# A change to a kernel

A Trainium2 kernel in raw Bass. Each change is traced through the code before it is run; then its result is given, and at the end why.

## The inputs

From the reference program:

~~~python
D_MODEL = 1024
BATCH = 1
SEQ = 256
DEPTH = 2
GRID_W = 64
CTX_LEN = 256
N_MIXERS = 2
N_ATTN_LAYERS = (DEPTH + N_MIXERS - 1) // N_MIXERS
N_RET_LAYERS = DEPTH // N_MIXERS
HEAD_DIM = 64
N_HEADS = D_MODEL // HEAD_DIM
N_KV_HEADS = N_HEADS // 4
GQA_GROUP = N_HEADS // N_KV_HEADS
WINDOW = 128
ATTN_BLOCK = 128
ATTN_PROJ = (N_HEADS + 2 * N_KV_HEADS) * HEAD_DIM
RET_HEADS = D_MODEL // 256
RET_QK_DIM = D_MODEL // RET_HEADS
RET_V_DIM = 2 * D_MODEL // RET_HEADS
RET_VWIDTH = 2 * D_MODEL
RET_CHUNK = 128
RET_PROJ = 2 * D_MODEL + 2 * RET_VWIDTH
D_FF = -(-8 * D_MODEL // (3 * 256)) * 256
ROPE_BASE = 10000.0
EPS = 1e-6
NEG_INF = -1e30
CHUNK = 64
WIN_CHUNKS = WINDOW // CHUNK
BAND = (WIN_CHUNKS + 1) * CHUNK
ATTN_WIDTH = D_MODEL // 2
N_Q_HEADS = ATTN_WIDTH // HEAD_DIM
N_KV_HEADS_2 = N_Q_HEADS // 4
KV_WIDTH = N_KV_HEADS_2 * HEAD_DIM
LRU_WIDTH = D_MODEL
LRU_BLOCKS = 16
LRU_BLOCK = LRU_WIDTH // LRU_BLOCKS
CONV_WIDTH = 4
LRU_C = 8.0
N_MEM = 256
def setup_inputs(seed=0):
    out = dict(first_inputs(seed))
    for name, value in second_inputs(seed + 1).items():
        if name != "x":
            out[name + "_2"] = value
    return out
def setup_inputs(seed=0):
    import zlib
    import numpy as np
    out = dict(_drawn_inputs(seed))
    spreads = {}
    factors = {'norm1_g': 6.348,
     'norm2_g': 5.336,
     'attn_q_norm': 8.0,
     'attn_k_norm': 8.0,
     'attn_sink': 8.0,
     'ret_gn_g': 8.0,
     'gate_bias_2': 3.754,
     'attn_sinks_2': 200.0,
     'lru_ba_2': 64.0,
     'lru_bx_2': 200.0,
     'mem_norm_2': 8.0,
     'ffn1_norm_2': 8.0,
     'w_attn_out_2': 12.498,
     'conv_w_2': 7.709,
     'conv_b_2': 64.0,
     'lru_wa_2': 8.0,
     'lru_wx_2': 24.435,
     'lru_lambda_2': 8.0,
     'ffn2_norm_2': 8.0,
     'w_lru_out_2': 2.852}
    for name, (base, spread) in spreads.items():
        noise = np.random.default_rng([zlib.crc32(name.encode()), seed]).standard_normal(out[name].shape)
        drawn = base * np.exp(spread * noise) if base else spread * noise
        out[name] = jnp.asarray(drawn.astype(out[name].dtype))
    for name, factor in factors.items():
        out[name] = (out[name] * factor).astype(out[name].dtype)
    return out
~~~

## The kernel

This version passes the check below. Parts that the changes do not touch are left out, as marked.

~~~python
from contextlib import ExitStack
import numpy as np
import concourse.bass as bass
from concourse import mybir
F32 = mybir.dt.float32
F32R = mybir.dt.float32r
ALU = mybir.AluOpType
ACT = mybir.ActivationFunctionType
P = 128
D = 1024
DC = D // P
S = 256
FF = 2816
FC = FF // P
COLS = 256
# ... lines 16 to 65 left out
class Job:
# ... lines 67 to 80 left out
    def done(self, l=None):
        return self.taken(l, self.iters - 1, self.per - 1)
# ... lines 83 to 93 left out
SECOND = ["gua", "dna", "memk", "memv", "xr", "yr", "q", "kvlru", "gates", "cq", "lru_out", "attn_out",
          "mem_out", "w_out", "gub", "dnb"]
def plan():
    two = lambda n: columns(DC, n)
    jobs = {
# ... lines 99 to 102 left out
        "gates": two(3 * D), "kvlru": Job([4, 4, 2, 2], [1, 1, 2, 2, 3, 3], 1), "q": two(512), "cq": two(512),
# ... lines 104 to 155 left out
def build(nc, a, out, const_at):
    J = JOBS
    st = ExitStack()
    with st:
        def sb(name, shape, dt=F32, on=st):
            return on.enter_context(nc.sbuf_tensor(name, shape, dt))
        def sem(name):
            return st.enter_context(nc.semaphore(name))
# ... lines 164 to 221 left out
        (gates, gy, XR, XC, R, GI, k_d, v_2, km, vm, probs2, probs_t2, bias2) = arena(
            ("gates", [P, 24, S], F32), ("gy", [P, DC, S], F32), ("XR", [P, DC, S + 4], F32), ("XC", [P, DC, S], F32),
            ("R", [P, DC, S], F32), ("GI", [P, DC, S], F32), ("k_d", [P, 2, S], F32),
            ("v_2", [P, 2, P], F32), ("km", [P, MH, S], F32), ("vm", [P, 2, 512], F32), ("probs2", [P, 4, S], F32),
            ("probs_t2", [P, 2, 2, S], F32), ("bias2", [P, 2, 2 * S], F32))
# ... lines 227 to 239 left out
        acc = st.enter_context(nc.psum_tensor("acc", [P, 2, 2, 512], F32))
        wk = st.enter_context(nc.psum_tensor("wk", [P, 4, 512], F32))
        sc_ps = [wk[:, 0], wk[:, 1]]
        pt_ps = [wk[:, 2], acc[:, 0, 1]]
        o_ps = [wk[:, 3], acc[:, 1, 1]]
        ro_ps = [[wk[:, 2], wk[:, 3]], [acc[:, 1, 0], acc[:, 1, 1]]]
        ry_ps = [[acc[:, 0, 0], acc[:, 0, 1]]] * (RH - 1) + [[wk[:, 0], wk[:, 1]]]
# ... lines 247 to 249 left out
        units_used = sem("units_used")
        acc_free = sem("acc_free")
# ... lines 252 to 272 left out
        swp_ok, rot_ok, rope_ok = sem("swp_ok"), sem("rot_ok"), sem("rope_ok")
        dx_in, dx_e, dc_e, d_ok, rs_ok, rp_ok, ro_ok = [sem(k) for k in ("dx_in", "dx_e", "dc_e", "d_ok", "rs_ok", "rp_ok", "ro_ok")]
        dx_a, bn_ok, mv_ok, gs_ok, gr_ok, y_ok, yt_ok, z_ok, zh_ok, z_done = [sem(k) for k in (
            "dx_a", "bn_ok", "mv_ok", "gs_ok", "gr_ok", "y_ok", "yt_ok", "z_ok", "zh_ok", "z_done")]
        sums_ok = sem("sums_ok")
        cur_ok, conv_ok, xch_ok, xc_ok, zero_ok = [sem(k) for k in ("cur_ok", "conv_ok", "xch_ok", "xc_ok", "zero_ok")]
        e2_ok, cl_ok, mu_ok, gx_ok, b_ok, scan_ok, lru_ok, lruh_ok, lru_done = [sem(k) for k in (
            "e2_ok", "cl_ok", "mu_ok", "gx_ok", "b_ok", "scan_ok", "lru_ok", "lruh_ok", "lru_done")]
        vt_ok, v2_ok, bias_ok = sem("vt_ok"), sem("v2_ok"), sem("bias_ok")
        sum2_ok, mg_ok, mgh_ok, mg_done = [sem(k) for k in ("sum2_ok", "mg_ok", "mgh_ok", "mg_done")]
        soft_ok, pad_ok, z_part = [sem(k) for k in ("soft_ok", "pad_ok", "z_part")]
        fin_t, stored = sem("fin_t"), sem("stored")
        fin_ok = [sem("fin_ok_0"), sem("fin_ok_1")]
        def const(name):
            o, n = const_at[name]
            return a["shape_constants"][:, o:o + n]
        def chunks(w, k0, nk):
            return w[k0 * P:(k0 + nk) * P, :].rearrange("(k p) n -> p k n", p=P)
        def groups_first():
            gs = []
            for h in range(HEADS):
                for ctx in range(2):
                    half = slice(64 * (h % 2), 64 * (h % 2) + 64)
                    keys = slice(S, 2 * S) if ctx else slice(0, 2 * S)
                    tiles = range(2, 4) if ctx else range(4)
                    gs.append(dict(
                        q=[qk[half, h // 2, ctx * S + r * P:ctx * S + (r + 1) * P] for r in range(2)],
                        k=k_dup[half, h // GROUP, keys], nk=keys.stop - keys.start,
                        mask=[window[:, r, keys] for r in range(2)], sink=sinks[:, h:h + 1], scale=HD ** -0.5,
                        v=[v_tok[:, t, 64 * (h // GROUP):64 * (h // GROUP) + 64] for t in tiles],
                        out=o_ps[h // 2 % 2][half, ctx * S:(ctx + 1) * S], pair=h // 2, last=(h % 2 and ctx),
                        probs=probs, probs_t=probs_t, acc=o_ps[h // 2 % 2][:, 0:2 * S],
                        hi=h_hi[:, h // 2, :], lo=h_lo[:, h // 2, :]))
            return gs
        def groups_window():
            gs = []
            for h in range(WH):
                half = slice(64 * (h % 2), 64 * (h % 2) + 64)
                gs.append(dict(
                    q=[q_2[half, h // 2, r * P:(r + 1) * P] for r in range(2)], k=k_d[half, h // 4, :], nk=S,
                    mask=[bias2[:, h % 2, r * S:(r + 1) * S] for r in range(2)], bias=True, sink=sink_l[:, h:h + 1],
                    scale=HD ** -0.5, v=[v_2[:, t, 64 * (h // 4):64 * (h // 4) + 64] for t in range(2)],
                    out=o_ps[h // 2 % 2][half, 0:S], pair=h // 2, last=h % 2, probs=probs2, probs_t=probs_t2,
                    acc=o_ps[h // 2 % 2][:, 0:S], hi=h_hi[:, h // 2, 0:S], lo=h_lo[:, h // 2, 0:S]))
            return gs
        def groups_memory():
            gs = []
            for h in range(MH):
                gs.append(dict(
                    q=[cq_2[:, h, r * P:(r + 1) * P] for r in range(2)], k=km[:, h, :], nk=S, mask=[nomask[:, :]] * 2,
                    sink=None, scale=P ** -0.5, v=[vm[:, t, P * h:P * h + P] for t in range(2)],
                    out=o_ps[h % 2][:, 0:S], pair=PAIRS_WIN + h, last=True, probs=probs2, probs_t=probs_t2, acc=o_ps[h % 2][:, 0:S],
                    hi=h_hi[:, 4 + h, 0:S], lo=h_lo[:, 4 + h, 0:S]))
            return gs
        def normed_in(n, half):
            return nf if not half else nf_c if isinstance(n, int) else nf_m
        def norm_sums(n, half):
            return wk[:, 2 if half else 3, 0:S]
        def attn_base(which, l):
            if which == "first":
                return 0, 0
            return ITEMS0 + l * (ITEMS_WIN + ITEMS_MEM), PAIRS0 + l * (PAIRS_WIN + PAIRS_MEM)
        T_LAG, N_LAG, O_LAG, H_LAG, L_LAG = 3, 2, 5, 7, 8
        def attn_steps(groups):
# ... lines 337 to 342 stand in the diff
        HEAD_ORDER = [8, 9] + list(range(8))
        fin_ps = [[wk[:, 0], wk[:, 1]], [wk[:, 2], acc[:, 0, 0]]]
        block = st.enter_context(nc.Block())
        @block.sync
        def _(sp):
            def stream(name, src, l=None):
                job = J[name]
                def one(it):
                    for p in range(job.body):
                        sp.wait_ge(lo_done, job.unit(l, it, p) + 1)
                        s = src(l, it, p)
                        slot = raw[:, p % SLOTS]
                        dst = slot[:, 0:s.shape[1], :] if s.shape[2] == COLS else \
                            slot[:, 0:2, :].rearrange("p k n -> p (k n)").rearrange("p (c j) -> p c j", j=64)
                        sp.dma_start(dst, s).then_inc(load[p % SLOTS], 16)
                if job.iters == 1:
                    one(0)
                else:
                    with sp.Fori(0, job.iters) as it:
                        one(it)
            def plain(w, k_chunks, col0=0, n=None):
                per = -(-k_chunks // KCH)
                n = n or w.shape[-1]
                def src(l, it, p):
                    m = w if l is None else w[l]
                    b, u = divmod(p, per)
                    blocks = 2
                    while per * blocks % SLOTS:
                        blocks += 2
                    k0 = u * KCH
                    view = chunks(m, k0, min(KCH, k_chunks - k0))[:, :, col0:col0 + n]
                    wide = view[:, :, bass.ts(it, blocks * COLS)]
                    return wide[:, :, b * COLS:(b + 1) * COLS]
                return src
            def gate_up(gate, up):
                def src(l, it, p):
                    b, u = divmod(p, 2)
                    m = (gate, up)[b] if l is None else (gate, up)[b][l]
                    return chunks(m, u * KCH, KCH)[:, :, bass.ts(it, COLS)]
                return src
            sp.dma_start(ident[:, :], const("ident")).then_inc(in_prm0, 16)
            sp.dma_start(prm_rows[0:96, 0, :], a["ada_b"].rearrange("l (r f) -> (l r) f", f=P)).then_inc(in_prm0, 16)
            sp.dma_start(prm_rows[96:104, 0, :], a["c"].rearrange("l (r f) -> (l r) f", f=P)).then_inc(in_prm0, 16)
            sp.dma_start(prm_rows[104:112, 0, :], a["c_ctx"].rearrange("(r f) -> r f", f=P)).then_inc(in_prm0, 16)
            sp.dma_start(prm_rows[112:128, 0, :], a["norm1_g"].rearrange("l (r f) -> (l r) f", f=P)).then_inc(in_prm0, 16)
            stream("ada0a", plain(a["ada_w"][0], DC, 0, 2 * D))
            wqkv = a["attn_w_qkv"][0]
            stream("q0", plain(wqkv, DC, 0, D))
            stream("kv0", plain(wqkv, DC, D, 512))
            stream("ada0b", plain(a["ada_w"][0], DC, 2 * D, 4 * D))
            stream("ada1", plain(a["ada_w"][1], DC))
            stream("wo0", plain(a["attn_w_o"][0], DC))
            stream("gu0", gate_up(a["ffn_w_in"][0][:, 0:FF], a["ffn_w_in"][0][:, FF:2 * FF]))
            stream("dn0", plain(a["ffn_w_out"][0], FC))
            wr = a["ret_w_qkvg"][0]
            stream("rq", plain(wr, DC, 0, D))
            stream("rk", plain(wr, DC, D, D))
            stream("rv", plain(wr, DC, 2 * D, 2 * D))
            stream("rg", plain(wr, DC, 4 * D, 2 * D))
            stream("rwo", plain(a["ret_w_o"][0], 16))
            stream("gu1", gate_up(a["ffn_w_in"][1][:, 0:FF], a["ffn_w_in"][1][:, FF:2 * FF]))
            stream("dn1", plain(a["ffn_w_out"][1], FC))
            with sp.Fori(0, LAYERS2) as l:
                stream("gua", gate_up(a["ffn1_w_gate_2"], a["ffn1_w_up_2"]), l)
# ... lines 407 to 416 left out
                def kvlru(l, it, p):
# ... lines 418 to 420 left out
                stream("kvlru", kvlru, l)
# ... lines 422 to 434 left out
        def _(pool):
            def tokens(dst, src, s):
                for r in range(2):
                    pool.dma_start(dst[:, r * D:(r + 1) * D], src[0, r * P:(r + 1) * P, :]).then_inc(s, 16)
# ... lines 439 to 469 left out
            pool.wait_ge(acc_free, J["dn0"].done())
# ... lines 471 to 474 left out
            with pool.Fori(0, LAYERS2) as l:
                pool.wait_ge(xch_ok, 1 + l)
                pool.tensor_tensor(h_lo[:, :, S:2 * S], XC[:], h_hi[:, :, S:2 * S], ALU.subtract).then_inc(xc_ok, 1)
                pool.wait_ge(acc_free, J["kvlru"].done(l))
# ... lines 479 to 496 left out
        def _(pe):
# ... lines 498 to 585 left out
            def turn_chunk(name, c, dst):
# ... lines 587 to 589 left out
                return pe.matmul(dst, ada_s[0:4, c * P:(c + 1) * P], sel[0:4, :], start=True, stop=True)
# ... lines 591 to 603 left out
            def norm(n, half, l=None):
                pe.wait_ge(sq_ok, n + 1 if l is None else 3 + l)
                src, dst = normed_in(n, half), norm_sums(n, half)
                for c in range(DC):
                    mm = pe.matmul(dst, ones[:, :], src[:, c, :], start=(c == 0), stop=(c == DC - 1))
                mm.then_inc(ss_ok, 1)
            def turn_in(src, s, banks):
                pe.wait_ge(s, 32)
                for g in range(4):
# ... lines 613 to 616 left out
                    dst = banks[g].rearrange("p (c t) -> p c t", c=2)
                    for c in range(2):
                        for r in range(2):
                            f = r * D + (2 * g + c) * P
                            mm = pe.transpose(dst[:, c, r * P:(r + 1) * P], src[:, f:f + P], ident[:, :])
# ... lines 622 to 663 left out
            def turn_parameters(dst, tiles):
                for t in tiles:
                    n = (P, CUR, CUR, PRM3)[t]
                    mm = pe.transpose(dst[:, t * P:t * P + n], prm_rows[0:n, t, :], ident[0:n, 0:n])
                mm.then_inc(prm_t, 1)
            turn_parameters(wk[:, 3], range(1))
# ... lines 670 to 673 left out
            turn_in(rows, in_x, [wk[:, 0], wk[:, 1], wk[:, 2], acc[:, 0, 1]])
            turn_in(rows_c, in_c, [wk[:, 0], wk[:, 1], wk[:, 2], acc[:, 0, 1]])
# ... lines 676 to 680 left out
            for c in range(12):
                turn_chunk("ada0a", c, wk[:, 0, 2 * c:2 * c + 2])
            norm(0, 0)
            norm(1, 1)
            for c in range(12, 16):
                mm = turn_chunk("ada0a", c, wk[:, 0, 2 * c:2 * c + 2])
# ... lines 687 to 689 left out
            turn_parameters(wk[:, 0], range(1, 4))
            both = slice(0, 2 * S)
            product("q0", tok=both, normed=(0, 8))
            def head_sums(cs):
                pe.wait_ge(in_attn, 96)
                for c in cs:
                    pe.wait_ge(hsq, c + 1)
                    pe.matmul(wk[0:20, 0, :], headsum[:, c, :], sq_b[:, c % 2, :], start=(c == 0), stop=(c == 9)).then_inc(hss, 1)
# ... lines 698 to 700 left out
            part_ps = [wk[:, 3], acc[:, 0, 1]]
            for c in range(11):
                if c < 10:
                    if c >= 2:
                        pe.wait_ge(hn, c - 1)
                    pe.matmul(wk[:, 1 + c % 2, :], headback[0:20, HEAD_ORDER[c], :], sd_b[0:20, 0, :], start=True, stop=True).then_inc(hback, 1)
# ... lines 707 to 715 left out
            pe.wait_ge(acc_free, J["kv0"].done())
# ... lines 717 to 724 left out
            def scores(h):
                pe.wait_ge(rope_ok, 8)
                for kt in range(4):
                    if h and kt % 2 == 0:
                        pe.wait_ge(rp_ok, 2 * (h - 1) + kt // 2 + 1)
                    for d in range(2):
                        mm = pe.matmul(wk[:, kt // 2, (kt % 2) * S:(kt % 2) * S + S], r_k[:, 2 * h + d, kt * P:(kt + 1) * P],
                                       r_q[:, 2 * h + d, :], start=(d == 0), stop=(d == 1))
                    if kt % 2:
                        mm.then_inc(rs_ok, 1)
            def values(h):
                pe.wait_ge(acc_free, J["rv"].done())
                pe.wait_ge(rp_ok, 2 * h + 2)
                if h == 1:
                    pe.wait_ge(acc_free, J["rg"].done())
                for r in range(2):
                    if h >= 2:
                        pe.wait_ge(y_ok, 2 * (h - 2) + r + 1)
                    for kt in range(4):
                        mm = pe.matmul(ro_ps[h % 2][r], r_p[:, kt, r * P:(r + 1) * P], r_v[:, kt, RV * h:RV * (h + 1)],
                                       start=(kt == 0), stop=(kt == 3))
                    mm.then_inc(ro_ok, 1)
            def turn_y(h):
                if h:
                    pe.wait_ge(z_ok, h)
                else:
                    pe.wait_ge(acc_free, J["rg"].done())
                for r in range(2):
                    pe.wait_ge(y_ok, 2 * h + r + 1)
                    for c in range(4):
                        o = ry_ps[h][c // 2][:, (c % 2) * S + r * P:(c % 2) * S + (r + 1) * P]
                        mm = pe.transpose(o, r_y[:, r, c * P:(c + 1) * P], ident[:, :])
                mm.then_inc(yt_ok, 1)
            for h in range(RH):
                scores(h)
                values(h)
                if h:
                    turn_y(h - 1)
            turn_y(RH - 1)
            pe.wait_ge(z_ok, RH - 1)
            product("rwo", hi=z_hi, lo=z_lo, needs=lambda u, b: (z_done, u + 1), squared=True)
            turn_in(rows, in_m, [wk[:, 0], wk[:, 1], wk[:, 2], wk[:, 0]])
            product("gu1", normed=8 * 6)
            product("dn1", hi=hid_hi, lo=hid_lo, needs=lambda u, b: (hid_ok, 11 + min(2 * u + 2, 11)), squared=True)
            mem = slice(S, 2 * S)
            with pe.Fori(0, LAYERS2) as l:
                n0 = NORMS1 + l * 4
                product("gua", l, normed=8 * NORMS1 + l * 32)
                norm(n0 + 1, 1, l)
                product("dna", l, hi=hid_hi, lo=hid_lo, needs=lambda u, b: (hid_ok, 22 + min(2 * u + 2, 11) + l * 22), squared=True)
                product("memk", l, tok=mem, needs=lambda u, b: (h_ok, 8 * (NORMS1 + 2) + l * 32))
                product("memv", l, rows_of=range(2, 4))
                product("xr", l, normed=8 * (NORMS1 + 2) + l * 32)
                product("yr", l)
                product("q", l)
                job = J["kvlru"]
                slot_free(job, l, 0, 0)
                slot_free(job, l, 0, 1)
                for p in range(2):
                    unit_ready(job, l, 0, p)
                    for cb in range(2):
                        for k in range(KCH):
                            for i, (ws, xs) in enumerate(((w_hi, h_hi), (w_hi, h_lo), (w_lo, h_hi))):
                                mm = pe.matmul(acc[:, 1 - cb, 0, 0:S], ws[:, p, k, cb * P:(cb + 1) * P], xs[:, p * KCH + k, 0:S],
                                               start=(p == 0 and k == 0 and i == 0), stop=(p == 1 and k == KCH - 1 and i == 2))
                    mm.then_inc(units_used, 1)
                pe.wait_ge(xc_ok, 1 + l)
                for p in range(2, 4):
                    unit_ready(job, l, 0, p)
# ... lines 794 to 802 stand in the diff
                product("gates", l)
                pe.wait_ge(acc_free, J["kvlru"].done(l))
                for r in range(2):
                    mm = pe.transpose(wk[:, 3, r * P:(r + 1) * P], v_T[:, r * P:(r + 1) * P], ident[:, :])
                mm.then_inc(vt_ok, 1)
                product("cq", l)
                pe.wait_ge(acc_free, J["cq"].done(l))
                pe.wait_ge(lru_done, 1 + l)
                pe.wait_ge(v2_ok, 1 + l)
                def recurrence_out(i):
                    k, quarter = divmod(i + 1, 4)
                    job, (it, p) = J["lru_out"], divmod(k, J["lru_out"].body)
                    (b, u), (cb, half) = divmod(p, 2), divmod(quarter, 2)
                    if u == 0 and quarter == 0:
                        slot_free(job, l, it, b)
                    if quarter == 0:
                        unit_ready(job, l, it, p)
                    o, c = acc[:, b % 2, 0, cb * S:(cb + 1) * S], slice(cb * P, (cb + 1) * P)
                    for k in range(half * KCH // 2, (half + 1) * KCH // 2):
                        for n, (ws, xs) in enumerate(((w_hi, h_hi), (w_hi, h_lo), (w_lo, h_hi))):
                            mm = pe.matmul(o, ws[:, p % SLOTS, k, c], xs[:, u * KCH + k, mem],
                                           start=(u == 0 and cb == 0 and k == 0 and n == 0),
                                           stop=(u == 1 and k == KCH - 1 and n == 2), skip_group_check=True)
                    if quarter == 3:
                        mm.then_inc(units_used, 1)
                recurrence_out(-1)
                attention("second", groups_window() + groups_memory(), l, recurrence_out)
                _, pair0 = attn_base("second", l)
                product("attn_out", l, needs=lambda u, b: (o_done, pair0 + PAIRS_WIN + (PAIRS_MEM if b else 0)))
                product("mem_out", l, hi=h_hi[:, 4:8, :], lo=h_lo[:, 4:8, :])
                product("w_out", l, tok=mem, needs=lambda u, b: (mg_done, 2 * u + 2 + l * 4), squared=True)
                product("gub", l, normed=8 * (NORMS1 + 3) + l * 32)
                product("dnb", l, hi=hid_hi, lo=hid_lo, needs=lambda u, b: (hid_ok, 33 + min(2 * u + 2, 11) + l * 22), squared=True)
            for c in range(DC):
                pe.wait_ge(nf_ok, 8 * NORM_LAST + c + 1)
                for r in range(2):
                    mm = pe.transpose(fin_ps[r][c // 4][:, (c % 4) * P:(c % 4 + 1) * P], nf[:, c, r * P:(r + 1) * P], ident[:, :])
                    if c % 4 == 3:
                        mm.then_inc(fin_t, 1)
        @block.scalar
        def _(act):
            def split(job, l, it, p):
                s, nk = p % SLOTS, job.unit_chunks[p]
                act.wait_ge(load[s], job.loaded(l, it, p))
                act.wait_ge(units_used, job.unit(l, it, p) + 1)
                act.copy(w_hi[:, s, 0:nk, :], raw[:, s, 0:nk, :]).then_inc(hi_done, 1)
            def split_diag(job, l, p):
                act.wait_ge(load[p], job.loaded(l, 0, p))
                act.wait_ge(zero_ok, 1 + l)
                src = raw[:, p, 0:2, :].rearrange("p k n -> p (k n)").rearrange("p (c j) -> p c j", j=64)
                dst = w_diag[:, p - 2, 0].rearrange("p (c j) -> p c j", j=P)
                act.copy(dst[0:64, :, 0:64], src[0:64])
                act.copy(dst[64:128, :, 64:128], src[64:128]).then_inc(hi_done, 1)
            def block_done(job, l, it, b):
                act.wait_ge(units_used, job.unit(l, it, job.ends[b]) + SLOTS + 1)
            def ending(job, e):
                return [b for b in range(job.per) if job.ends[b] == e]
            def step(name, evac, l, it, p):
                job = J[name]
                if name == "kvlru" and p >= 2:
                    split_diag(job, l, p)
                else:
                    split(job, l, it, p)
# ... lines 866 to 930 left out
            def pair_deviations(n, shift, layer=0, between=None):
# ... lines 932 to 934 left out
                for half, dst in enumerate((std, std_c)):
                    act.activation(dst[:], norm_sums(n + half, half), ACT.Sqrt, bias=eps[:, 0:1], scale=1.0 / D).then_inc(std_ok, 1)
# ... lines 937 to 1010 left out
                    act.activation(sq_of[:, b % 2], x, ACT.Square).then_inc(sqb_ok, 1)
                return evac
            def q0(l, it, b):
                act.copy(qk[:, bass.ts(it, 4), :][:, 2 * b:2 * b + 2, :], acc[:, b % 2]).then_inc(acc_free, 1)
            def kv0(l, it, b):
                if b == 0:
                    act.copy(qk[:, 8:10, :], acc[:, 0]).then_inc(acc_free, 1)
                else:
                    act.copy(v_tok[:].rearrange("p t n -> p (t n)"), acc[:, 1].rearrange("p a n -> p (a n)"))\
                        .then_inc(acc_free, 1)
            def gate_up(name, T, n0):
                def evac(l, it, b):
                    n = n0 + it + (l * 22 if l is not None else 0)
                    buf = act_buf[:, :, 0:T]
                    if b == 0:
                        if not (isinstance(n, int) and n == 0):
                            act.wait_ge(hid_ok, n)
                        act.activation(buf, acc[:, 0, :, 0:T], ACT.Silu).then_inc(acc_free, 1)
                    else:
                        act.wait_ge(acc_free, J[name].taken(l, it, 1))
                        act.copy(hid_hi[:, bass.ts(it, 2), 0:T], buf).then_inc(hid_hi_ok, 1)
                return evac
            def rope(n0, keys):
                def evac(l, it, b):
                    o = acc[:, b % 2]
                    n = n0 + 2 * it + b
                    if keys:
                        act.copy(r_k[:, bass.ts(it, 4), S:2 * S][:, 2 * b:2 * b + 2, :], o[:, :, S:2 * S])
                    if not (isinstance(n, int) and n == 0):
                        act.wait_ge(rope_ok, n)
                    act.copy(swp[0:64], o[64:128, :, 0:S])
                    act.copy(swp[64:128], o[0:64, :, 0:S]).then_inc(swp_ok, 1)
                return evac
            def rv(l, it, b):
                act.wait_ge(rope_ok, 8)
                act.copy(r_v[:, :, bass.ts(it, 2 * COLS)][:, :, b * COLS:(b + 1) * COLS],
                         acc[:, b % 2].rearrange("p a (r n) -> p (a r) n", r=2)).then_inc(acc_free, 1)
            def rg(l, it, b):
                act.activation(r_g[:, bass.ts(it, 4), :][:, 2 * b:2 * b + 2, :], acc[:, b % 2, :, 0:S], ACT.Silu)\
                    .then_inc(acc_free, 1)
            def memk(l, it, b):
                act.copy(km[:, 2 * b:2 * b + 2, :], acc[:, b, :, 0:S]).then_inc(acc_free, 1)
            def memv(l, it, b):
                act.copy(vm[:, :, b * COLS:(b + 1) * COLS], acc[:, b, :, 0:S]).then_inc(acc_free, 1)
            def xr(l, it, b):
                act.copy(XR[:, bass.ts(it, 4), 4:4 + S][:, 2 * b:2 * b + 2, :], acc[:, b, :, 0:S]).then_inc(acc_free, 1)
            def yr(l, it, b):
                act.activation(gy[:, bass.ts(it, 4), :][:, 2 * b:2 * b + 2, :], acc[:, b, :, 0:S], ACT.Gelu_apprx_tanh)\
                    .then_inc(acc_free, 1)
            def gates_e(l, it, b):
                for cb in range(2):
                    col = cur[:, bass.ts(it, 4)][:, 2 * b + cb:2 * b + cb + 1]
                    ins = act.activation(gates[:, bass.ts(it, 4), :][:, 2 * b + cb, :], acc[:, b, cb, 0:S], ACT.Sigmoid, bias=col)
                ins.then_inc(acc_free, 1)
            def kvlru(l, it, b):
                if b == 0:
                    act.copy(v_T[:], acc[:, 0, 0, 0:S]).then_inc(acc_free, 1)
                elif b == 1:
                    for g in range(2):
                        for half in range(2):
                            ins = act.copy(k_d[64 * half:64 * half + 64, g, :], acc[64 * g:64 * g + 64, 1, 0, 0:S])
                    ins.then_inc(acc_free, 1)
                else:
# ... lines 1074 to 1080 stand in the diff
                act.copy(q_2[:, 2 * b:2 * b + 2, :], acc[:, b, :, 0:S]).then_inc(acc_free, 1)
            def cq_e(l, it, b):
                act.copy(cq_2[:, 2 * b:2 * b + 2, :], acc[:, b, :, 0:S]).then_inc(acc_free, 1)
            def mem_out(l, it, b):
                act.wait_ge(mg_ok, 1 + b + l * 4)
                act.copy(h_hi[:, 2 * b:2 * b + 2, S:2 * S], gates[:, 2 * b:2 * b + 2, :]).then_inc(mgh_ok, 1)
            act.wait_ge(setup, 2)
            act.wait_ge(prm_ok, 1)
            act.activation(c_act[:], prm[:, 0, C_COL:C_COL + 16], ACT.Silu).then_inc(c_ok, 1)
            act.wait_ge(c_ok, 1)
            cc = c_act[:].rearrange("p (w k) -> p k w", w=2)
            act.copy(c_parts[:].rearrange("p k (w s) -> p k w s", s=2)[:, :, :, 0], cc).then_inc(c_hi_ok, 1)
            head("ada0a")
            rest("ada0a", None)
            squares(0, 0, (x_done, 4))
            squares(1, 1, (x_done, X_START))
            head("q0", None, "ada0a", None)
            pair_deviations(0, 0)
            rest("q0", q0)
            act.wait_ge(soft_v, 1)
            act.activation(soft_e[:], soft_t[:], ACT.Exp).then_inc(soft_a, 1)
            head("kv0", None, "q0", q0)
            rest("kv0", kv0)
            act.preload_act_table(ACT.Sqrt)
            for c in range(10):
                if c == 8:
                    tail("kv0", kv0)
                act.wait_ge(acc_free, J["kv0"].taken(None, 0, 0) if c >= 8 else J["q0"].done())
                if c >= 2:
                    act.wait_ge(hss, c - 1)
                act.activation(sq_b[:, c % 2, :], qk[:, c, :], ACT.Square).then_inc(hsq, 1)
            act.wait_ge(hss, 10)
            act.activation(sd_b[0:20, 0, :], wk[0:20, 0, :], ACT.Sqrt, bias=eps[0:20, 0:1], scale=1.0 / HD).then_inc(hstd, 1)
            act.preload_act_table(ACT.Exp)
            for i in range(-SIDE_START - 1, 0):
                beside_first(i)
                c = {-7: 0, -5: 1}.get(i)
                if c is not None:
                    act.wait_ge(hqk, c + 1)
                    for g in range(2):
                        for half in range(2):
                            act.copy(k_dup[64 * half:64 * half + 64, 2 * c + g, :], qk[64 * g:64 * g + 64, 8 + c, :]).then_inc(kd_ok, 1)
            attention("first", groups_first(), None, beside_first, SIDE_TURNS)
            head("wo0")
            rest("wo0", squared_both("wo0", 0), None, None, [lambda: None] * J["wo0"].iters)
            act.preload_act_table(ACT.Sqrt)
            head("gu0", None, "wo0", squared_both("wo0", 0))
            pair_deviations(2, 3)
            rest("gu0", gate_up("gu0", 2 * S, 0), None, ACT.Silu)
            head("dn0", None, "gu0", gate_up("gu0", 2 * S, 0))
            rest("dn0", squared_both("dn0", 3))
            act.preload_act_table(ACT.Sqrt)
            head("rq", None, "dn0", squared_both("dn0", 3))
            pair_deviations(4, 0, 1, lambda: step("rq", None, None, 0, 3))
            rest("rq", rope(0, False), first=4)
            head("rk", None, "rq", rope(0, False))
            rest("rk", rope(4, True))
            head("rv", None, "rk", rope(4, True))
            def decays(h):
                d = r_ds[h % 2]
                act.wait_ge(dx_in, h + 1)
                act.activation(d[:, 0:2, :], d[:, 0:2, :], ACT.Exp).then_inc(dx_e, 1)
                act.activation(d[:, 2:4, :], since, ACT.Exp, scale=decay[:, 0, h:h + 1]).then_inc(dc_e, 1)
                if h:
                    act.wait_ge(d_ok, h)
                act.activation(back_c, since, ACT.Exp, scale=decay[:, 1, 4 + h:5 + h], bias=decay[:, 2, 4 + h:5 + h]).then_inc(dc_e, 1)
            def gn(h):
                for r in range(2):
                    act.wait_ge(mv_ok, 2 * h + r + 1)
                    act.activation(gstd[:, r:r + 1], mv[:, r, 1:2], ACT.Sqrt, bias=eps[:, 0:1]).then_inc(gs_ok, 1)
            def z_high(h):
                act.wait_ge(z_ok, h + 1)
                act.copy(z_hi[:, 4 * h:4 * h + 4, :], act_buf[:].rearrange("p a (b t) -> p (a b) t", b=2)).then_inc(zh_ok, 1)
            act.wait_ge(in_tabs, 48)
            decays(0)
            decays(1)
            rest("rv", rv)
            head("rg", None, "rv", rv)
            rest("rg", rg, None, ACT.Silu)
            head("rwo", None, "rg", rg)
            for h in range(RH + 2):
                if 2 <= h + 2 < RH:
                    decays(h + 2)
                if h >= 2:
                    z_high(h - 2)
                if h < RH:
                    gn(h)
            rest("rwo", squared("rwo"))
            act.preload_act_table(ACT.Sqrt)
            head("gu1", None, "rwo", squared("rwo"))
            deviations(6, 0, 3, layer=1)
            rest("gu1", gate_up("gu1", S, 11), None, ACT.Silu)
            head("dn1", None, "gu1", gate_up("gu1", S, 11))
            rest("dn1", squared("dn1"))
            with act.Fori(0, LAYERS2) as l:
                n0 = NORMS1 + l * 4
                step("gua", None, l, 0, 0)
                act.preload_act_table(ACT.Sqrt)
                deviations(n0, 0, between=lambda c: step("gua", None, l, 0, c // 2) if c in (2, 4) else None)
                rest("gua", gate_up("gua", S, 22), l, ACT.Silu)
                squares(n0 + 1, 1, (x_done, X_MEM))
                head("dna", l, "gua", gate_up("gua", S, 22))
                deviations(n0 + 1, 1, between=lambda c: step("dna", None, l, 0, 2 + c // 2) if c in (2, 4) else None)
                rest("dna", squared("dna"), l, first=5)
                head("memk", l, "dna", squared("dna"))
                rest("memk", memk, l)
                head("memv", l, "memk", memk)
                act.preload_act_table(ACT.Sqrt)
                def memv_xr(c):
                    if c == 1:
                        step("memv", None, l, 0, 3)
                    if c in (3, 5, 7):
                        step("xr", None, l, 0, (c - 3) // 2)
                        evacuate("memv", memv, l, 0, (c - 3) // 2 + 1)
                deviations(n0 + 2, 0, between=memv_xr)
                rest("xr", xr, l)
                head("yr", l, "xr", xr)
                rest("yr", yr, l, ACT.Gelu_apprx_tanh)
                head("q", l, "yr", yr)
                act.preload_act_table(ACT.Sigmoid)
                act.wait_ge(conv_ok, 32 + l * 32)
                act.copy(h_hi[:, :, S:2 * S], XC[:]).then_inc(xch_ok, 1)
                rest("q", q_e, l)
                head("kvlru", l, "q", q_e)
# ... lines 1205 to 1210 stand in the diff
                    for c in range(DC):
                        act.activation(R[:, c, :], R[:, c, :], ACT.Exp, scale=cur[:, CUR + c:CUR + c + 1]).then_inc(e2_ok, 1)
                def multiplier():
                    act.wait_ge(cl_ok, 1 + l)
                    act.activation(XR[:, :, 0:S], XR[:, :, 0:S], ACT.Sqrt, scale=-1.0, bias=ones[:, 0:1]).then_inc(mu_ok, 1)
                rest("gates", gates_e, l, ACT.Sigmoid, [a_squared, a_itself, multiplier])
                head("cq", l, "gates", gates_e)
                act.wait_ge(lru_ok, 1 + l)
                act.copy(h_hi[:, :, S:2 * S], XC[:]).then_inc(lruh_ok, 1)
                rest("cq", cq_e, l)
                head("lru_out", l, "cq", cq_e)
                def recurrence_out(i):
                    for k in range(OUT_UNITS + LAG):
                        it, p = divmod(k, J["lru_out"].body)
                        if k >= LAG and split_step(k) == i:
                            if k < OUT_UNITS:
                                step("lru_out", None, l, it, p)
                            else:
                                step("attn_out", None, l, 0, k - OUT_UNITS)
                attention("second", groups_window() + groups_memory(), l, recurrence_out)
                rest("attn_out", None, l)
                head("mem_out", l, "attn_out", None)
                rest("mem_out", None, l)
                for p in range(SLOTS):
                    step("w_out", None, l, 0, p)
                    mem_out(l, 0, p)
                rest("w_out", squared("w_out"), l, first=SLOTS)
                act.preload_act_table(ACT.Sqrt)
                head("gub", l, "w_out", squared("w_out"))
                deviations(n0 + 3, 0)
                rest("gub", gate_up("gub", S, 33), l, ACT.Silu)
                head("dnb", l, "gub", gate_up("gub", S, 33))
                rest("dnb", squared("dnb"), l)
            act.preload_act_table(ACT.Sqrt)
            deviations(NORM_LAST, 0, split_out=False)
            for n, r, half in ((1, 0, 0), (2, 1, 0), (4, 1, 1)):
                act.wait_ge(fin_t, n)
                act.copy(rows[:, r * D + half * 512:r * D + (half + 1) * 512], fin_ps[r][half]).then_inc(fin_ok[r], 1)
        @block.vector
        def _(dve):
            def split(job, l, it, p):
                s, nk = p % SLOTS, job.unit_chunks[p]
                dve.wait_ge(hi_done, job.unit(l, it, p) + 1)
                dve.tensor_tensor(w_lo[:, s, 0:nk, :], raw[:, s, 0:nk, :], w_hi[:, s, 0:nk, :], ALU.subtract).then_inc(lo_done, 1)
            def split_diag(job, l, p):
                src = raw[:, p, 0:2, :].rearrange("p k n -> p (k n)").rearrange("p (c j) -> p c j", j=64)
                hi, lo = [w_diag[:, p - 2, n].rearrange("p (c j) -> p c j", j=P) for n in range(2)]
                dve.wait_ge(hi_done, job.unit(l, 0, p) + 1)
                dve.tensor_tensor(lo[0:64, :, 0:64], src[0:64], hi[0:64, :, 0:64], ALU.subtract)
                dve.tensor_tensor(lo[64:128, :, 64:128], src[64:128], hi[64:128, :, 64:128], ALU.subtract).then_inc(lo_done, 1)
            def block_done(job, l, it, b):
                dve.wait_ge(units_used, job.unit(l, it, job.ends[b]) + SLOTS + 1)
            def ending(job, e):
                return [b for b in range(job.per) if job.ends[b] == e]
            def step(name, l, it, p):
                job = J[name]
                if name == "kvlru" and p >= 2:
                    split_diag(job, l, p)
                else:
                    split(job, l, it, p)
            def evacuate(name, evac, l, it, e):
                for b in ending(J[name], e):
                    if evac:
                        block_done(J[name], l, it, b)
# ... lines 1275 to 1343 left out
            def attention(which, groups, l=None, beside=None):
# ... lines 1345 to 1347 left out
                for i in attn_steps(groups):
# ... lines 1349 to 1362 left out
                    done = 0 <= j < len(items)
                    k = j % 8
                    if done:
# ... lines 1366 to 1373 left out
                    if done:
                        dve.wait_ge(den_ok, first + j + 1)
                        dve.reciprocal(srec[:, k:k + 1], sden[:, k:k + 1]).then_inc(rec_ok, 1)
                    if done:
# ... lines 1378 to 1395 left out
            def square_last(name, l=None):
                n = J[name].iters * J[name].per - 1
                dve.wait_ge(acc_free, J[name].done(l))
# ... lines 1399 to 1401 left out
            def residual(layer, gate, both, bpi):
                def evac(l, it, b):
                    x = xT[:, bass.ts(it, 2 * bpi), :]
                    for cb in range(2):
                        for half in range(2 if both else 1):
                            t = slice(half * S, half * S + S)
                            col = mod[:, layer, bass.ds(gate * 8 + it * 2 * bpi + 2 * b + cb, 1), half]
                            ins = dve.scalar_tensor_tensor(x[:, 2 * b + cb, t], acc[:, b % 2, cb, t], col, x[:, 2 * b + cb, t],
                                                           ALU.mult, ALU.add)
                    ins.then_inc(acc_free, 1)
# ... lines 1412 to 1429 left out
            def rope(n0, dst):
                def evac(l, it, b):
# ... lines 1432 to 1436 left out
                    dve.tensor_tensor(dst[:, bass.ts(it, 4), 0:S][:, 2 * b:2 * b + 2, :], rot[:], swp[:], ALU.add).then_inc(rope_ok, 1)
# ... lines 1438 to 1462 left out
            def inputs():
                banks = [wk[:, 0], wk[:, 1], wk[:, 2], acc[:, 0, 1]]
# ... lines 1465 to 1474 left out
            dve.tensor_copy(prm[:, 0, :], wk[:, 3, 0:P]).then_inc(prm_ok, 1)
# ... lines 1476 to 1487 left out
            def first_modulations():
                dve.wait_ge(ada_sum, 1)
                modulations(1, 0, wk[:, 0, 0:32].rearrange("p (c w) -> p c w", w=2), 0, 16)
            pair_norm(0, gain_at(0, 0), 0, before=first_modulations)
            dve.wait_ge(prm_t, 2)
            dve.tensor_copy(prm[:, 1:3, 0:CUR], wk[:, 0, P:3 * P].rearrange("p (t n) -> p t n", t=2)[:, :, 0:CUR]).then_inc(prm_ok, 1)
            dve.tensor_copy(prm[:, 3, 0:PRM3], wk[:, 0, 3 * P:3 * P + PRM3]).then_inc(prm_ok, 1)
# ... lines 1495 to 1502 left out
            def chained(ins):
                ins.then_inc(soft_ok, 1)
# ... lines 1505 to 1528 left out
            part_ps = [wk[:, 3], acc[:, 0, 1]]
            for c in range(11):
                if c < 10:
# ... lines 1532 to 1534 left out
                    dve.scalar_tensor_tensor(qk[:, n, :], qk[:, n, :], prm[:, 3, col:col + 1], wk[:, 1 + c % 2, :], ALU.mult, ALU.mult)\
# ... lines 1536 to 1585 left out
            for h in range(RH + 2):
                if h < RH:
                    dve.wait_ge(d_ok, h + 1)
                    for b in range(2):
# ... lines 1590 to 1592 left out
                        dve.scalar_tensor_tensor(r_p[:, 2 * b:2 * b + 2, :], wk[:, b, :].rearrange("p (k n) -> p k n", k=2), RQ ** -0.5,
# ... lines 1594 to 1607 left out
                if h >= 2:
                    g = h - 2
                    dve.wait_ge(acc_free, J["rg"].done())
# ... lines 1611 to 1629 left out
            turned_in(8, 1, [wk[:, 0], wk[:, 1], wk[:, 2], wk[:, 0]])
# ... lines 1631 to 1636 left out
            with dve.Fori(0, LAYERS2) as l:
# ... lines 1638 to 1663 left out
                def conv(w):
                    for c in range(DC):
                        src, tap = XR[:, c, 1 + w:1 + w + S], cur[:, CONV_W + 8 * w + c:CONV_W + 8 * w + c + 1]
                        if w == 0:
                            ins = dve.tensor_scalar(XC[:, c, :], src, tap, cur[:, CONV_B + c:CONV_B + c + 1], ALU.mult, ALU.add)
                        else:
                            dve.wait_ge(conv_ok, 8 * (w - 1) + c + 1 + l * 32)
                            ins = dve.scalar_tensor_tensor(XC[:, c, :], src, tap, XC[:, c, :], ALU.mult, ALU.add)
                        ins.then_inc(conv_ok, 1)
                dve.memset(XR[:, :, 0:4], 0.0).then_inc(pad_ok, 1)
                dve.wait_ge(pad_ok, 1 + l)
                dve.wait_ge(acc_free, J["xr"].done(l))
# ... lines 1676 to 1680 left out
                head("kvlru", l, "q", None)
                rest("kvlru", None, l)
                head("gates", l, "kvlru", None)
# ... lines 1684 to 1700 left out
                dve.tensor_copy(v_2[:].rearrange("p r n -> p (r n)"), wk[:, 3, 0:S]).then_inc(v2_ok, 1)
# ... lines 1702 to 1750 left out
~~~

## The check

Each version is built for the chip and then run in the instruction-level simulator with its race detector on. The run must end, and the outputs must be finite and agree with the reference within bounds. A version can fail by a data race, a semaphore race, a deadlock, NaN or inf, wrong values, a read of memory that it has not written, or a refusal by the build. The simulator fills memory that was never written with NaN and refuses most reads of bytes that still belong to an earlier tile.

## Change 1, to the kernel above

~~~diff
--- before.py
+++ after.py
@@ -337,6 +337,8 @@
             return range(2 * len(groups) - 2 + L_LAG + 1)
         def group_at(i, lag, groups):
             return (i - lag) // 2 if (i - lag) % 2 == 0 and 0 <= (i - lag) // 2 < len(groups) else None
+        def lru_ps(b):
+            return acc[:, b % 2] if b < 4 else wk[:, 2 * (b - 4):2 * (b - 4) + 2]
         OUT_UNITS = J["lru_out"].body * J["lru_out"].iters
         def split_step(k):
             return min(max(4 * (k - SLOTS) + 3, 0), 4 * OUT_UNITS - 2)
@@ -794,9 +796,9 @@
                     wh, wl = w_diag[:, p - 2, 0], w_diag[:, p - 2, 1]
                     for c in range(DC):
                         b = 2 * (p - 1) + c // 4
-                        if c % 4 == 0:
+                        if c % 4 == 0 and b < 4:
                             slot_free(job, l, 0, b)
-                        o = acc[:, b % 2, (c % 4) // 2, (c % 2) * S:(c % 2) * S + S]
+                        o = lru_ps(b)[:, (c % 4) // 2, (c % 2) * S:(c % 2) * S + S]
                         for i, (w, x) in enumerate(((wh, h_hi), (wh, h_lo), (wl, h_hi))):
                             mm = pe.matmul(o, w[:, c * P:(c + 1) * P], x[:, c, mem], start=(i == 0), stop=(i == 2))
                     mm.then_inc(units_used, 1)
@@ -1074,7 +1076,7 @@
                     dst, bias = (R, BA) if b < 4 else (GI, BX)
                     for c in range(4):
                         cc = 4 * (b % 2) + c
-                        ins = act.activation(dst[:, cc, :], acc[:, b % 2, c // 2, (c % 2) * S:(c % 2) * S + S], ACT.Sigmoid,
+                        ins = act.activation(dst[:, cc, :], lru_ps(b)[:, c // 2, (c % 2) * S:(c % 2) * S + S], ACT.Sigmoid,
                                              bias=cur[:, bias + cc:bias + cc + 1])
                     ins.then_inc(acc_free, 1)
             def q_e(l, it, b):
@@ -1205,6 +1207,7 @@
                 rest("kvlru", kvlru, l)
                 head("gates", l, "kvlru", kvlru)
                 def a_squared():
+                    act.wait_ge(acc_free, J["kvlru"].done(l))
                     for c in range(DC):
                         act.activation(XR[:, c, 0:S], R[:, c, :], ACT.Exp, scale=cur[:, CUR + 8 + c:CUR + 9 + c]).then_inc(e2_ok, 1)
                 def a_itself():
~~~

### Trace

1. The hunks in order.
 - Hunk 1 adds `lru_ps(b)`: `acc[:, b % 2]` for b below 4, else `wk[:, 2*(b-4):2*(b-4)+2]`.
 - Hunk 2 (PE, kvlru units 2 and 3) drops `slot_free` for blocks 4 and 5 and sends their matmuls to `lru_ps(b)`.
 - Hunk 3 (ScalarE evacuation) reads `lru_ps(b)` into `R` or `GI`.
 - Hunk 4 adds a wait on `acc_free` for kvlru's last block before `a_squared`.

2. Indices. With p=2, `b = 2 * (p - 1) + c // 4` gives 2 for c=0..3 and 3 for c=4..7. With p=3 it gives 4 and 5. Block 4 takes wk banks 0 and 1, block 5 takes banks 2 and 3. The view is [P,2,512]; c=0 lands in plane 0, columns 0:256; c=3 in plane 1, columns 256:512; c=7 in wk bank 3, columns 256:512. The evacuation's local c has the same `c // 2` and `(c % 2) * S`. The `b` there is a static block number from the job's ends [1,1,2,2,3,3], so the Python test `b < 4` is legal. Block 4 fills GI chunks 0..3 and block 5 fills 4..7, as before.

3. Operand rules: each output is 256 fp32 in one bank, and ScalarE may read PSUM. Two regions share a bank, both with `start=(i == 0)`. Does the second start spoil the first sum? The first group has stopped by then, and the Trainium skill's PSUM page says a start clears bits and not data. The finished sum survives.

4. Who evacuates too early? ScalarE's `block_done` waits `units_used` for unit 3. PE increments it on the last matmul of c=7, and matmuls complete in program order per the Trainium skill's TensorE page. Blocks 4 and 5 are therefore both written before either read, which also keeps ScalarE off wk while PE writes it.

5. What frees wk before block 4, with `slot_free` gone? Earlier users of banks 2 and 3 in this layer are the norm sums. ScalarE reads them for the Sqrt, and the normalised chunks follow from that. PE waits in `memk` for `h_ok` at `8 * (NORMS1 + 2) + l * 32`, and `xr` carries `normed=8 * (NORMS1 + 2) + l * 32`. The body of `product` is left out, but its argument names that norm, whose output `xr` consumes. Both reads precede kvlru.

6. Banks 0 and 1 at l=0: the last writer is `turn_in(rows, in_m, ...)`, evacuated by VectorE's `turned_in(8, 1, ...)`. ScalarE's `squares(n0 + 1, 1, (x_done, X_MEM))` waits for that, and PE's `norm` waits `sq_ok`. At l=1 the last users are attention's scores, transposes and outputs of layer 0. `attn_out` and `mem_out` wait `o_done` for the pairs, which are derived from those reads. No reader stays open.

7. What writes wk after blocks 4 and 5? The first printed one is `pe.transpose(wk[:, 3, ...], v_T...)`, after `pe.wait_ge(acc_free, J["kvlru"].done(l))`. That value counts block 5's evacuation. Attention's scores in wk 0 and 1 come after the cq wait, later still.

8. acc slots. Block 2 keeps its wait for block 0 and block 3 for block 1. The next product, `gates`, reuses acc 0 and 1, last held by blocks 2 and 3. Its slot waits use the `acc_free` count; the body of `slot_free` is left out, but a count reaching kvlru blocks 4 and 5 is later than blocks 2 and 3. All six kvlru increments come from ScalarE in queue order, as do those of q and gates, so no other engine can fill the count.

9. Does any data order go with the two removed waits? Formerly PE saw blocks 2 and 3 taken before unit 3 ended, so ScalarE learned through `units_used` that its own `R` writes had landed. `a_squared` reads `R` on the same engine. The added `acc_free` wait at `done(l)` covers blocks 2 to 5. `a_itself` follows it on the queue. VectorE's reads of `GI` are in left-out lines; `e2_ok` increments now come after that wait too.

10. Could the new wait hang? The evacuations of kvlru are issued by ScalarE in `head("gates", l, "kvlru", kvlru)`, before `rest("gates", ...)` calls `a_squared`. They depend on unit 3 only, which PE reaches after blocks 0 and 1 are taken. PE now waits less, so no cycle appears.

11. Weighing: nothing found fails. The riskiest access is PE's write of block 5 into wk banks 2 and 3 with no slot wait. It is closed in front by the `h_ok` wait in `memk` and the normed `xr`, and behind by `pe.wait_ge(acc_free, J["kvlru"].done(l))`. The forecast is a pass, with a small remainder for the left-out `slot_free` and VectorE lines.

Verdict before the run: it passes the check (chance of passing: 90 in 100).

### Result

The version passed the check.

## Why change 1 passed

A near version failed with a data race:

~~~text
RaceCondition: Single-core race (core 0)
READ(R) without proper synchronization with prior op WRITE(R) which is Activation instruction #971, but this READ is only synchronized with Activation instructions through #969.
Prior Instruction I-13494 : ACT Activation wait:S[units_used]>=R[Activation_tmp_13491] out=[dt.float32@R_set:[[2048, 128], [1, 256]]] in=[dt.float32@acc_set:[[2048, 128], [1, 256]], dt.float32@cur_set+80:[[136, 128], [1, 1]], 1, 0] func=ActivationFunctionType.Sigmoid 
[cut]
~~~

From that version to this one:

~~~diff
--- before.py
+++ after.py
@@ -1208,4 +1208,5 @@
                 head("gates", l, "kvlru", kvlru)
                 def a_squared():
+                    act.wait_ge(acc_free, J["kvlru"].done(l))
                     for c in range(DC):
                         act.activation(XR[:, c, 0:S], R[:, c, :], ACT.Exp, scale=cur[:, CUR + 8 + c:CUR + 9 + c]).then_inc(e2_ok, 1)
~~~

The move to `wk` removes more than a bank wait. Before it, PE ran `slot_free(job, l, 0, b)` for blocks 4 and 5, so unit 3 could finish only after blocks 2 and 3 were evacuated into `R`. ScalarE then waited on `units_used` for unit 3, and so learned that its own `R` writes had landed. With `if c % 4 == 0 and b < 4:` that path is gone, and `a_squared` reads `R` on the engine that wrote it.

The near version differs only in lacking `act.wait_ge(acc_free, J["kvlru"].done(l))`. Its message names an `Activation` with Sigmoid, writing `R` from `acc_set`, both without an offset. That fits block 2, chunk 0. The read was synchronized only through #969, the write is #971. The reader is not printed; it is likely the first Exp of `a_squared`. The added wait needs all six kvlru increments of `acc_free`, hence both blocks of `R`.

The deciding rule comes from the message: queue order on one engine does not order a read after a write. The Trainium skill's VectorE page agrees, with a measured ScalarE case of an accumulator output read stale as a scale. The near version on a chip: not run.

In `wk`, the later `v_T` transpose is held back by PE's own wait for the same count.

The trace in hindsight. The forecast was right. Step 9 decided it: it found the lost route through `units_used` and the wait that replaces it. Three details are false. Step 6, on banks 0 and 1, says "the last users are attention's scores, transposes and outputs of layer 0"; of the three, only the scores (`sc_ps`) use those banks, while in `wk` `pt_ps` uses bank 2 and `o_ps` uses bank 3. Step 6 also says that `attn_out` and `mem_out` wait `o_done`; only the call for `attn_out` carries that wait, and its second block asks for all the pairs of the layer before `mem_out` starts. Step 10 says that the kvlru evacuations "depend on unit 3 only"; by the ends [1, 1, 2, 2, 3, 3], blocks 0 and 1 need unit 1, blocks 2 and 3 need unit 2, and only blocks 4 and 5 need unit 3. The conclusions of both steps are unaffected. Steps 5, 6, 8 and 10 rested on left-out bodies, among them those of `product`, `attention`, `turned_in` and `slot_free`. The pass settles for the simulator the doubts about freeing `wk`, the slots of `gates`, the reads of `GI`, and a hang.

To carry over. When a PSUM slot wait is removed because the output moves to other banks, check which engine was also learning through it that its own writes had landed, and whether a later read on that engine has another wait.
